# A change to a kernel

A Trainium2 kernel in Tile. Each change is traced through the code before it is run; then its result is given, and at the end why.

## The inputs

From the reference program:

~~~python
D_MODEL = 1024
BATCH = 1
SEQ = 2048
DEPTH = 1
CHUNK = 64
GROUP_W = 512
N_GROUPS = 3
D_MIX = N_GROUPS * GROUP_W
H_A = 4
DH_A = GROUP_W // H_A
CONV_K = 4
POOL_WINDOWS = (2, 4, 8, 16)
N_POOL = len(POOL_WINDOWS)
DC_B = GROUP_W // N_POOL
H_C = 4
DH_C = GROUP_W // H_C
N_MEM = 256
EPS = 1e-6
_SIZES = (2 * GROUP_W, GROUP_W, GROUP_W, GROUP_W, 2 * H_A, GROUP_W, GROUP_W, GROUP_W, GROUP_W)
N_IN = sum(_SIZES)
_OFFS = tuple(int(v) for v in np.cumsum(_SIZES)[:-1])
kernel_name = "hybrid_mlstm_pool_memattn_block"
_drawn_inputs = setup_inputs
def setup_inputs(seed: int = 0) -> dict:
    key = jax.random.key(seed)
    ks = jax.random.split(key, 16)
    nrm = jax.random.normal
    f32 = jnp.float32
    x = nrm(ks[0], (BATCH, SEQ, D_MODEL), f32)
    mem = nrm(ks[1], (BATCH, N_MEM, D_MODEL), f32)
    norm_g = 1.0 + 0.1 * nrm(ks[2], (DEPTH, D_MODEL), f32)
    w_in = nrm(ks[3], (DEPTH, D_MODEL, N_IN), f32) * D_MODEL ** -0.5
    b_i = 0.1 * nrm(ks[4], (DEPTH, H_A), f32)
    b_f = jnp.linspace(3.0, 6.0, H_A, dtype=f32)[None, :] + 0.1 * nrm(ks[5], (DEPTH, H_A), f32)
    b_gates = jnp.concatenate([b_i, b_f], axis=-1)
    conv_w = nrm(ks[6], (DEPTH, CONV_K, 2 * GROUP_W), f32) * CONV_K ** -0.5
    conv_b = 0.02 * nrm(ks[7], (DEPTH, 2 * GROUP_W), f32)
    mlstm_norm_g = 1.0 + 0.1 * nrm(ks[8], (DEPTH, GROUP_W), f32)
    pool_w = nrm(ks[9], (DEPTH, N_POOL, DC_B, DC_B), f32) * DC_B ** -0.5
    pool_scale = 1.0 + 0.1 * nrm(ks[10], (DEPTH, GROUP_W), f32)
    mem_norm_g = 1.0 + 0.1 * nrm(ks[11], (DEPTH, D_MODEL), f32)
    w_mem_kv = nrm(ks[12], (DEPTH, D_MODEL, 2 * GROUP_W), f32) * D_MODEL ** -0.5
    w_out = nrm(ks[13], (DEPTH, D_MIX, D_MODEL), f32) * D_MIX ** -0.5
    final_norm_g = 1.0 + 0.1 * nrm(ks[14], (D_MODEL,), f32)
    return {"x": x, "mem": mem, "norm_g": norm_g, "w_in": w_in, "b_gates": b_gates,
            "conv_w": conv_w, "conv_b": conv_b, "mlstm_norm_g": mlstm_norm_g,
            "pool_w": pool_w, "pool_scale": pool_scale, "mem_norm_g": mem_norm_g,
            "w_mem_kv": w_mem_kv, "w_out": w_out, "final_norm_g": final_norm_g}
def setup_inputs(seed=0):
    import zlib
    import numpy as np
    out = dict(_drawn_inputs(seed))
    spreads = {}
    factors = {'conv_b': 24.902, 'mem_norm_g': 8.0, 'mlstm_norm_g': 4.166, 'pool_scale': 4.37}
    for name, (base, spread) in spreads.items():
        noise = np.random.default_rng([zlib.crc32(name.encode()), seed]).standard_normal(out[name].shape)
        drawn = base * np.exp(spread * noise) if base else spread * noise
        out[name] = __import__('jax').numpy.asarray(drawn.astype(out[name].dtype))
    for name, factor in factors.items():
        out[name] = (out[name] * factor).astype(out[name].dtype)
    return out
~~~

## The kernel

This version passes the check below. Parts that the changes do not touch are left out, as marked.

~~~python
import math
from contextlib import ExitStack
import numpy as np
import concourse.bacc as bacc
import concourse.bass as bass
import concourse.tile as tile
from concourse import mybir
from concourse.bass_utils import run_bass_kernel_spmd
from concourse.masks import make_identity
F32 = mybir.dt.float32
F32R = mybir.dt.float32r
AF = mybir.ActivationFunctionType
ALU = mybir.AluOpType
AX = mybir.AxisListType
P = 128
SEQ = 2048
D = 1024
KD = D // P
NB = 4
BW = SEQ // NB
NT = SEQ // P
H = 4
GW = 512
NMEM = 256
MT = NMEM // P
KO = 3 * GW // P
WINS = (2, 4, 8, 16)
EPS = 1e-6
BIG = 1e30
SC = 1.0 / math.sqrt(P)
HL = 15
C_NG, C_MG, C_CW, C_CB, C_OG, C_RAT, NCOL = 0, 8, 16, 48, 56, 64, 128
FORMS = ("A11", "S2", "A12", "S1", "S3", "S4", "A22")
CH_ORDER = (("A11", "B11", "P", True), ("S2", "T2", "U", True), ("A12", "B21", "P", False),
            ("S1", "T1", "V", True), ("S3", "T3", "W", True), ("S4", "B22", "V", False), ("A22", "N4", "W", False))
TOK_ORDER = (("A11", "B11", "P", True), ("A12", "B21", "P", False), ("S2", "T2", "U", True),
             ("S1", "T1", "V", True), ("S3", "T3", "W", True), ("S4", "B22", "V", False), ("A22", "N4", "W", False))
def hybrid_block(tc, xT, xn, memT, wch, wuT, wtok, wgt, wkm, wvm, wo, pw, cols, bg, gf, out):
    nc = tc.nc
    V, A, G, T = nc.vector, nc.scalar, nc.gpsimd, nc.tensor
    dma = nc.sync.dma_start
    dma_out = nc.scalar.dma_start
    NC_ = NT * H
    def r32(t):
        return t.bitcast(F32)
    now = [0]
    due = []
    def later(n, fn):
        due.append((now[0] + n, fn))
    def tick():
        now[0] += 1
        ready = [f for t, f in due if t <= now[0]]
        due[:] = [(t, f) for t, f in due if t > now[0]]
        for f in ready:
            f()
    def flush():
        while due:
            tick()
    def pool(name, bufs=1, side="left"):
        cm = tc.tile_pool(name=name, bufs=bufs, side=side, reuse_waits="tile")
        return cm, cm.__enter__()
    def close(cm):
        cm.__exit__(None, None, None)
    with ExitStack() as outer:
        cp = outer.enter_context(tc.tile_pool(name="cp", bufs=1))
        dp = outer.enter_context(tc.tile_pool(name="dp", bufs=1, space=bass.MemoryType.DRAM))
        ps = outer.enter_context(tc.tile_pool(name="ps", bufs=2, space=bass.MemoryType.PSUM))
        def const(shape, name, dtype=F32):
            return cp.tile(shape, dtype, name=name, tag=name)
        def bank(shape, tag):
            return ps.tile(list(shape), F32, name=tag, tag=tag, bufs={"mm": 4}.get(tag, 2))
        col = const([P, NCOL], "col")
        ident = const([P, P], "ident")
        ones = const([P, P], "ones")
        mask = const([P, P], "mask")
# ... lines 76 to 78 left out
        ssq = const([P, NT], "ssq")
        rm = const([P, MT], "rm")
        gat = const([P, NT, 8], "gat")
        tcols = const([P, 3, NC_], "tcols")
# ... lines 83 to 88 left out
        d_qk = [dp.tile([P, 4, 8, P], F32, name=f"d_qk{b}", tag=f"d_qk{b}") for b in range(NB)]
        d_y = [dp.tile([P, 4, 8, P], F32, name=f"d_y{b}", tag=f"d_y{b}") for b in range(NB)]
        d_tok = [dp.tile([4, P, 3 * GW], F32, name=f"d_t{b}", tag=f"d_t{b}") for b in range(NB)]
        d_a = dp.tile([NC_, P], F32, name="d_a", tag="d_a")
        d_e = dp.tile([NC_, P], F32, name="d_e", tag="d_e")
        d_km = dp.tile([P, 2, H, NMEM], F32, name="d_km", tag="d_km")
        d_vm = dp.tile([P, 2, MT, GW], F32, name="d_vm", tag="d_vm")
        V.memset(ones, 1.0)
        V.memset(mhalf, -0.5)
        V.memset(halo, 0.0)
        make_identity(nc, ident)
        G.memset(mask, 0.0)
        G.affine_select(out=mask, in_=mask, compare_op=ALU.is_ge, fill=BIG, base=0,
                        pattern=[[1, P]], channel_multiplier=-1)
        xcm, xp = pool("xp", side="right")
        wcm, wb = pool("wb")
        ecm, ep = pool("ep")
        pools = {}
        def misc(shape, name, dtype=F32, tag=None, bufs=None):
            return pools["m"].tile(shape, dtype, name=name, tag=tag or name, bufs=bufs)
        def ev(name, dtype=F32, shape=(P, BW), tag=None):
            tag = tag or (name if name in ("s1", "u2") else "e")
            return ep.tile(list(shape), dtype, name=name, tag=tag, bufs=1 if tag == "e" else 2)
        def small(shape, name):
            return pools["m"].tile(shape, F32, name=name, tag="s" + "_".join(map(str, shape)), bufs=4)
        def xslot(i, shape, name, dtype=F32):
            return xp.tile(shape, dtype, name=name, tag=f"x{i}")
        def mm3(po, ah, al, bh, bl, first, last, pin=False):
            ins = T.matmul(po, ah, bh, start=first, stop=False, skip_group_check=True)
            if pin:
                tc.keep_in_program_order(ins)
            T.matmul(po, ah, bl, start=False, stop=False, skip_group_check=True)
            T.matmul(po, al, bh, start=False, stop=last, skip_group_check=True)
        def rsqrt_mean(dst, src, w, n):
            ms = small([P, 16], "ms")
            V.tensor_scalar(ms[:, :w], src, 1.0 / n, EPS, ALU.mult, ALU.add)
            G.tensor_tensor(dst, ms[:, :w], mhalf[:, :w], ALU.pow)
        def bcast(src_cols, w):
            dg = ev("dg", shape=(P, 4, P), tag="u2")
            for i in range(w):
                V.tensor_scalar(dg[:, i], ident, src_cols[:, i:i + 1], None, ALU.mult)
            pb = bank([P, 4, P], "aux")
            tc.keep_in_program_order(T.matmul(pb[:, :w], ones, dg[:, :w], start=True, stop=True))
            return pb[:, :w].rearrange("p a b -> p (a b)")
        xf = {}
        rbs = {}
        def make_y(s):
            return [[[misc([P, BW], f"y{i}{h}{k}") for k in range(4)] for h in range(2)] for i in range(2)]
        def load_y_raw(s, y, i, h):
            b = 2 * s + i
            for k in range(4):
                dma(y[i][h][k], xT[4 * h + k, :, b * BW:(b + 1) * BW])
        def scale_y(s, y, i, halves=(0, 1)):
            b = 2 * s + i
            if 0 in halves:
                rbs[b] = bcast(rt[:, 4 * b:4 * b + 4], 4)
            rb = rbs[b]
            for h in halves:
                for k in range(4):
                    g = col[:, C_NG + 4 * h + k:C_NG + 4 * h + k + 1]
                    V.scalar_tensor_tensor(y[i][h][k], y[i][h][k], g, rb, ALU.mult, ALU.mult)
        def x_split(f, srcs):
            fi = FORMS.index(f)
            xf[f] = []
            for k in range(4):
                t = xp.tile([P, 2, BW], F32R, name=f"x{f}_{k}", tag=f"x{4 * fi + k}")
                A.activation(t[:, 0], srcs[k], AF.Copy)
                V.tensor_tensor(t[:, 1], srcs[k], r32(t[:, 0]), ALU.subtract)
                xf[f].append(t)
        def x_steps(y):
            (a, b_), (c, d) = y
            e = [misc([P, BW], f"ye{k}") for k in range(4)]
            def each(eng, out, x0, x1, op):
                for k in range(4):
                    eng.tensor_tensor(out[k], x0[k], x1[k], op)
            return {
                "A11": lambda: x_split("A11", a),
                "A12": lambda: x_split("A12", b_),
                "pre": lambda: each(G, e, c, d, ALU.add),
                "S2": lambda: (each(V, c, a, c, ALU.subtract), each(V, a, e, a, ALU.subtract), x_split("S2", a)),
                "S1": lambda: x_split("S1", e),
                "S3": lambda: x_split("S3", c),
                "S4": lambda: (each(G, b_, b_, a, ALU.subtract), x_split("S4", b_)),
                "A22": lambda: x_split("A22", d),
            }
        NWF, NWR = 8, 4
        cache = {}
        class Quad:
            def __init__(self, kind, s, i):
                self.kind, self.s, self.i = kind, s, i
                self.tok = kind == "tok"
                self.order = TOK_ORDER if self.tok else CH_ORDER
                self.cost = 2 if self.tok else 1
                self.forms = {}
                self.held = {}
                self.raw = {}
                self.kept = not (self.tok and i == 0)
            def load(self, cols_=(0, 1)):
                if self.s and self.kept:
                    return
                B = self.raw
                if self.tok:
                    for j in range(2):
                        for h in range(2):
                            if f"B{h + 1}{j + 1}" in B or j not in cols_:
                                continue
                            t = wb.tile([P, 4, 256], F32, name="wr", tag="wr", bufs=4)
                            dma(t.rearrange("p a b -> p (a b)"), wtok[self.i, h, j])
                            B[f"B{h + 1}{j + 1}"] = t
                    return
                i = self.i
                js = {"qk": (2 * i, 2 * i + 1), "att": (12 + i, 16 + i), "pool": (None, 8 + i)}[self.kind]
                for j, ch in enumerate(js):
                    if ch is None:
                        u = wb.tile([P, D], F32, name="wr", tag="wr", bufs=4)
                        dma(u, wuT[i])
                        pwr = wb.tile([P, P], F32, name="pwr", tag="pwr")
                        dma(pwr, pw[:, i])
                    t = wb.tile([P, KD, P], F32, name="wr", tag="wr", bufs=4)
                    if ch is None:
                        for half in range(2):
                            pw_ = bank([P, 4, P], "aux")
                            for k in range(4):
                                o = (4 * half + k) * P
                                T.matmul(pw_[:, k], u[:, o:o + P], pwr, start=True, stop=True)
                            A.activation(t[:, 4 * half:4 * half + 4], pw_, AF.Copy)
                    else:
                        dma(t, wch[ch])
                    B[f"B1{j + 1}"], B[f"B2{j + 1}"] = t[:, 0:4], t[:, 4:8]
            def views(self, f, out):
                if self.tok:
                    self.forms[f] = [(out[k // 2][:, 0, k % 2], out[k // 2][:, 1, k % 2]) for k in range(4)]
                else:
                    self.forms[f] = [(out[0][:, 0, k], out[0][:, 1, k]) for k in range(4)]
            def slot(self, f):
                tag = "wf" if room["wf"] else "wr"
                room[tag] -= 1
                self.held.setdefault(f, []).append(tag)
                return wb.tile([P, 2, 2, 256] if self.tok else [P, 2, 4, P], F32R, name="wf", tag=tag, bufs={"wf": NWF, "wr": NWR}[tag])
            def prep(self, f):
                if self.s and self.kept:
                    out = []
                    for kept in cache[self.kind, self.i, f]:
                        t = self.slot(f)
                        dma(r32(t).rearrange("p a b c -> p (a b c)"), kept)
                        out.append(t)
                    self.views(f, out)
                    return
                B = self.raw
                if f == "T2":
                    G.tensor_tensor(B["B11"], B["B12"], B["B11"], ALU.subtract)
                    B["T1"] = B["B11"]
                    t2 = wb.tile([P, 4, 256 if self.tok else P], F32, name="wt2", tag="wt2", bufs=1)
                    V.tensor_tensor(t2, B["B22"], B["T1"], ALU.subtract)
                    B["T2"] = t2
                if f == "T3":
                    V.tensor_tensor(B["B12"], B["B22"], B["B12"], ALU.subtract)
                    B["T3"] = B["B12"]
                if f == "N4":
                    G.tensor_tensor(B["B21"], B["B21"], B["T2"], ALU.subtract)
                    B["N4"] = B["B21"]
                src = B[f]
                out, kept = [], []
                for kk in range(self.cost):
                    t = self.slot(f)
                    part = src[:, 2 * kk:2 * kk + 2] if self.tok else src
                    A.activation(t[:, 0], part, AF.Copy)
                    V.tensor_tensor(t[:, 1], part, r32(t[:, 0]), ALU.subtract)
                    out.append(t)
                    if self.kept:
                        n = f"d_{self.kind}{self.i}{f}{kk}"
                        d = dp.tile([P, D], F32, name=n, tag=n)
                        dma(d, r32(t).rearrange("p a b c -> p (a b c)"))
                        kept.append(d)
                cache[self.kind, self.i, f] = kept
                self.views(f, out)
        quads = []
        for s in range(2):
            rest = [x for i in range(4) for x in (("qk", i), ("pool", 3 - i))] + [("att", i) for i in range(4)]
            seq = [("tok", 0)] + rest + [("tok", 2), ("tok", 1)] if s == 0 else [("tok", 1), ("tok", 0)] + rest + [("tok", 2)]
            quads += [Quad(n, s, i) for n, i in seq]
        stream = [(q, f[1]) for q in quads for f in q.order]
        state = {"next": 0, "loaded": 0, "spare": False}
        room = {"wf": NWF, "wr": 0}
        last_raw = max(i for i, q in enumerate(quads) if not (q.s and q.kept))
        spare_from = stream[7 * last_raw + 7]
        def load_upto(q):
            while state["loaded"] <= quads.index(q):
                quads[state["loaded"]].load()
                state["loaded"] += 1
        def pump(only=None):
            while state["next"] < len(stream) if only is None else state["next"] < only:
                q, f = stream[state["next"]]
                if (q, f) == spare_from and not state["spare"]:
                    state["spare"] = True
                    room["wr"] += NWR
# ... lines 285 to 290 left out
                n = quads.index(q) + 1
                if n < len(quads) and f == ("N4" if q.tok else "T3"):
                    load_upto(quads[n])
        def used(q, f):
            for tag in q.held.pop(f):
                room[tag] += 1
            pump()
        def run_ch(q, d11, d12, d21, d22, done):
            banks = {}
            s1 = u2 = v = None
            for n, (xfm, wfm, acc, opens) in enumerate(q.order):
                if opens:
                    banks[acc] = bank([P, BW], "pt" if q.kind != "att" and acc in "UW" else "mm")
                pp = banks[acc]
                for k in range(4):
                    wh, wl = q.forms[wfm][k]
                    mm3(pp, wh, wl, xf[xfm][k][:, 0], xf[xfm][k][:, 1], opens and k == 0, k == 3, pin=q.kind == "att" and k == 0)
                if n == 0:
                    s1 = ev("s1")
                    A.activation(s1, pp, AF.Copy)
                elif n == 1:
                    u2 = ev("u2")
                    V.tensor_tensor(u2, pp, s1, ALU.add)
                elif n == 2:
                    if d11 is not None:
                        A.activation(d11, pp, AF.Copy)
                    done(0, pp)
                elif n == 3:
                    v = s1
                    V.tensor_tensor(v, pp, u2, ALU.add)
                elif n == 4:
                    V.tensor_tensor(d22, pp, v, ALU.add)
                    done(3, pp)
                elif n == 5:
                    V.tensor_tensor(d12, pp, u2, ALU.add)
                    done(1, pp)
                else:
                    V.tensor_tensor(d21, pp, u2, ALU.add)
                    done(2, pp)
                used(q, wfm)
                tick()
        def run_tok(q, step=None, pinned=False):
            n_, s = q.i, q.s
            func = (AF.Copy, AF.Sigmoid, AF.Silu)[n_]
            banks = {}
            s1, u2 = [None, None], [None, None]
            def store(t, i, j, bk):
                dma_out(d_tok[2 * s + i][2 * bk:2 * bk + 2, :, n_ * GW + 256 * j:n_ * GW + 256 * j + 256].rearrange("t p w -> p t w"),
                        t.rearrange("p (t w) -> p t w", t=2))
            for n, (xfm, wfm, acc, opens) in enumerate(q.order):
                if step is not None:
                    step(n)
                if opens:
                    tag = "mm" if acc in ("P", "V") else "pt"
                    banks[acc] = [bank([P, 2, 256], tag) for _ in range(2)]
                for bk in range(2):
                    pp = banks[acc][bk]
                    for r in range(2):
                        sl = slice((2 * bk + r) * P, (2 * bk + r + 1) * P)
                        for k in range(4):
                            wh, wl = q.forms[wfm][k]
                            xt = xf[xfm][k]
                            mm3(pp[:, r], xt[:, 0, sl], xt[:, 1, sl], wh, wl, opens and k == 0 and r == 0, k == 3,
                                pin=k == 0 and (opens and r == 1 or pinned and r == 0))
                    pf = pp.rearrange("p a b -> p (a b)")
                    if n == 0:
                        s1[bk] = ev("s1")
                        A.activation(s1[bk], pf, AF.Copy)
                    elif n == 1:
                        c11 = ev("c11", tag="u2")
                        A.activation(c11, pf, func)
                        store(c11, 0, 0, bk)
                    elif n == 2:
                        u2[bk] = ev("u2")
                        V.tensor_tensor(u2[bk], pf, s1[bk], ALU.add)
                    elif n == 3:
                        V.tensor_tensor(s1[bk], pf, u2[bk], ALU.add)
                    elif n == 4:
                        t = s1[bk]
                        V.tensor_tensor(t, pf, t, ALU.add)
                        if n_:
                            A.activation(t, t, func)
                        store(t, 1, 1, bk)
                    elif n == 5:
                        t = ev("c12", tag="s1")
                        V.tensor_tensor(t, pf, u2[bk], ALU.add)
                        if n_:
                            A.activation(t, t, func)
                        store(t, 0, 1, bk)
                    else:
                        t = u2[bk]
                        V.tensor_tensor(t, pf, t, ALU.add)
                        if n_:
                            A.activation(t, t, func)
                        store(t, 1, 0, bk)
                    if bk == 1:
                        used(q, wfm)
                    tick()
        def gates(s):
            g1, g2 = bank([P, BW], "aux"), bank([P, BW], "aux")
            gs = [ev(f"gs{i}", tag="u2") for i in range(2)]
            def prod(pp, f, wt, k0, first, last):
                for k in range(4):
                    w = wt[:, (k0 + k) * 16:(k0 + k) * 16 + P]
                    T.matmul(pp, w, xf[f][k][:, 0], start=first and k == 0, stop=False, skip_group_check=True)
                    T.matmul(pp, w, xf[f][k][:, 1], start=False, stop=last and k == 3, skip_group_check=True)
            prod(g1, "A11", wgp, 0, True, True)
            ga = ev("ga")
            V.tensor_copy(ga[0:16], g1[0:16])
            prod(g2, "S3", wgn, 0, True, False)
            prod(g1, "A12", wgp, 4, False, True)
            V.tensor_copy(gs[0][0:16], g1[0:16])
            prod(g2, "A22", wgp, 4, False, True)
            V.tensor_tensor(gs[1][0:16], g2[0:16], ga[0:16], ALU.add)
            def finish_gates():
                for i in range(2):
                    b = 2 * s + i
                    pg = bank([P, 4, 8], "aux")
                    for t in range(4):
                        T.matmul(pg[:, t], gs[i][0:16, t * P:(t + 1) * P], e16[0:16], start=True, stop=True)
                    V.tensor_tensor(gat[:, 4 * b:4 * b + 4], pg, bgb.unsqueeze(1).to_broadcast([P, 4, 8]), ALU.add)
            return finish_gates
        mhl = []
        def mem_load():
            pr = bank([P, MT], "pt")
            for i in range(4):
                raw = xslot(8 + i, [P, 2, NMEM], "mraw")
# ... lines 418 to 420 left out
                for q in range(2):
# ... lines 422 to 426 left out
                    A.activation(sq, raw[:, q], AF.Square)
                    for m in range(MT):
                        ins = T.matmul(pr[:, m:m + 1], sq[:, m * P:(m + 1) * P], ones[:, 0:1],
                                       start=k == 0 and m == 0, stop=k == KD - 1, skip_group_check=True)
                        tc.keep_in_program_order(ins)
            rsqrt_mean(rm, pr, MT, D)
        def square_rows(src, dst, slot):
            xr = xslot(slot, [P, D], "rows")
            dma(xr, src)
            A.activation(xr, xr, AF.Square, accum_out=dst)
        def block_rows(b):
            for t in range(4 * b, 4 * b + 4):
                square_rows(xn[t * P:(t + 1) * P], ssq[:, t:t + 1], (4, 5, 16, 17)[t % 4])
        nmw = [0]
        def mem_w(src, shape):
            n = nmw[0] % 2
            nmw[0] += 1
            raw = xslot(18 + n, shape, "mwraw")
            dma(raw, src)
            hi = xslot(20 + 2 * n, shape, "mwh", F32R)
            lo = xslot(21 + 2 * n, shape, "mwl", F32R)
            A.activation(hi, raw, AF.Copy)
            V.tensor_tensor(lo, raw, r32(hi), ALU.subtract)
            return hi, lo
        pkm = []
        def mem_k(h, W):
            pp = bank([P, NMEM], "mm")
            for k in range(KD):
                t = mhl[k // 2]
                mm3(pp, W[0][:, k], W[1][:, k], t[:, 0, k % 2], t[:, 1, k % 2], k == 0, k == KD - 1, pin=k == 0)
            pkm.append(pp)
        def mem_k_out(h):
            pp = pkm[h]
            raw = xslot(12 + h % 2, [P, NMEM], "kmt")
            V.tensor_tensor(raw, pp, rmb, ALU.mult)
            hl = xslot(14 + h % 2, [P, 2, NMEM], "kmhl", F32R)
            A.activation(hl[:, 0], raw, AF.Copy)
            V.tensor_tensor(hl[:, 1], raw, r32(hl[:, 0]), ALU.subtract)
            dma_out(d_km[:, :, h], r32(hl))
        pvm = []
        def mem_v(q, W):
            if q == 0:
                pvm.extend(bank([P, GW], "aux") for _ in range(MT))
            for i in range(MT):
                for kk in range(2):
                    k = 2 * q + kk
                    sl = slice(i * P, (i + 1) * P)
                    mm3(pvm[i], mhl[q][:, 0, kk, sl], mhl[q][:, 1, kk, sl], W[0][:, kk], W[1][:, kk], k == 0, k == KD - 1, pin=kk == 0)
            if q == 3:
                for i in range(MT):
                    raw = xslot(20 + i, [P, GW], "vmt")
                    V.tensor_scalar(raw, pvm[i], rm[:, i:i + 1], None, ALU.mult)
# ... lines 479 to 487 left out
        W = [mem_w(wkm[0], [P, KD, P])]
# ... lines 489 to 495 left out
        scale_y(0, y, 0, (0,))
        xs["A11"]()
        pump(2)
        mem_k(1, W[1])
        load_y_raw(0, y, 0, 1)
        scale_y(0, y, 0, (1,))
        xs["A12"]()
        block_rows(1)
        rsqrt_mean(rt[:, 4:8], ssq[:, 4:8], 4, D)
        load_y_raw(0, y, 1, 0)
        rmb = misc([P, NMEM], "rmb")
        Wv = []
        V.tensor_tensor(e16[0:16], ident[0:16, 0:8], ident[0:16, 8:16], ALU.add)
        V.memset(r32(wgp[:, KD * 16:]), 0.0)
        V.memset(r32(wgn[:, 4 * 16:]), 0.0)
# ... lines 511 to 517 left out
        def first(n):
            if n == 1:
                A.activation(rmb, bcast(rm, MT), AF.Copy)
                mem_k_out(0)
                mem_k_out(1)
# ... lines 523 to 526 left out
                load_upto(quads[0])
            elif n == 2:
                scale_y(0, y, 1)
                xs["pre"]()
                Wv.append(mem_w(wvm[0], [P, 2, GW]))
            elif 3 <= n < 7:
                if n == 3:
                    mem_k(3, W[3])
# ... lines 535 to 537 left out
                if n < 5:
                    Wv.append(mem_w(wvm[n - 1], [P, 2, GW]))
            for m, f in ((3, "S2"), (5, "S1"), (6, "S3"), (7, "S4"), (10, "A22")):
                if n == m:
                    xs[f]()
# ... lines 543 to 548 left out
        def conv_tiles():
            return ([misc([P, 3 + 2 * BW], "text", bufs=2) for _ in range(2)],
                    [misc([P, 2 * BW], "cacc", bufs=2) for _ in range(2)])
        def conv(q, tiles=None):
# ... lines 553 to 563 left out
                def tap(i):
                    V.scalar_tensor_tensor(c, t[:, i:i + 2 * BW], w(i), c, ALU.mult, ALU.add)
                def end():
                    A.activation(c, c, AF.Silu)
                    for i in range(2):
                        dma_out(d_qk[2 * s + i][:, :, jj, :], c[:, i * BW:(i + 1) * BW].rearrange("p (a b) -> p a b", a=4))
# ... lines 570 to 572 left out
            def done(n, pp):
                if n == 1:
                    later(1, lambda: finish_ch(1))
                if n == 2:
                    later(1, lambda: finish_ch(0))
            run_ch(q, ts[0][:, 3:3 + BW], ts[1][:, 3:3 + BW], ts[0][:, 3 + BW:], ts[1][:, 3 + BW:], done)
        def row_norms(t):
            xr = misc([P, D], "xnr")
            dma(xr, xn[t * P:(t + 1) * P])
            A.activation(xr, xr, AF.Square, accum_out=ssq[:, t:t + 1])
        def gate_stats():
            fg, ig = gat[:, :, H:2 * H], gat[:, :, 0:H]
            lf, u1, u2, igc = (small([P, NT, H], n) for n in ("lf", "u1", "u2", "igc"))
            e1, w1, l1, w2 = (small([P, NC_], n) for n in ("e1", "w1", "l1", "w2"))
            fl2 = lambda t: t.rearrange("p a b -> p (a b)")
# ... lines 588 to 596 left out
            V.tensor_tensor(l1, l1, w2, ALU.add)
            V.tensor_scalar(u2, fg, 0.0, None, ALU.min)
            V.tensor_tensor(fl2(lf), fl2(u2), l1, ALU.subtract)
            V.tensor_copy(igc, ig)
            gts = [misc([NC_, 8, P], f"gts{i}", tag="usum", bufs=2) for i in range(2)]
# ... lines 602 to 604 left out
            mpc, nal = small([P, 1], "mpc"), small([P, 1], "nal")
            def s1():
                for dst, t in ((igT, igc), (lfT, lf)):
                    pt = bank([NC_, P], "aux")
                    T.transpose(pt, fl2(t), ident)
                    V.tensor_copy(dst, pt)
                V.tensor_tensor_scan(bT, ones[:NC_], lfT, 0.0, ALU.mult, ALU.add)
                V.tensor_tensor(aT, igT, bT, ALU.subtract)
                V.tensor_tensor_scan(cm, ones[:NC_], aT, -3e38, ALU.mult, ALU.max)
            def s2():
                pt = bank([1, 2, NC_], "aux")
                T.matmul(pt[:, 0], bT[:, P - 1:P], ident[:NC_, :NC_], start=True, stop=True)
                T.matmul(pt[:, 1], cm[:, P - 1:P], ident[:NC_, :NC_], start=True, stop=True)
                V.tensor_copy(rows[:, 0:2], pt)
                V.tensor_tensor(gm, gm, bL, ALU.add)
# ... lines 620 to 642 left out
            def s4():
                pt = bank([P, 3, NC_], "aux")
                for i, t in enumerate((aT, wT, fl)):
                    T.transpose(pt[:, i], t, ident[:NC_, :NC_])
                V.tensor_copy(tcols, pt)
            for i, f in enumerate((s1, s2, s3, s4)):
                later(3 * i + 3, f)
        def emit_y(slot, b, pp, z):
            V.tensor_tensor(z, pp, z, ALU.mult)
            dma(d_y[b][:, :, slot, :], z.rearrange("p (a b) -> p a b", a=4))
        def attend(h, b, src, z):
            qh = misc([P, BW], "qh", F32R, bufs=2)
            ql = misc([P, BW], "ql", F32R, bufs=2)
            A.activation(qh, src, AF.Copy)
            V.tensor_tensor(ql, src, r32(qh), ALU.subtract)
            pes, pts, tt = [], [], []
            def scores(half):
                pS = bank([P, 2, NMEM], "aux")
                for i in range(2):
                    sl = slice((2 * half + i) * P, (2 * half + i + 1) * P)
                    mm3(pS[:, i], qh[:, sl], ql[:, sl], kv["k"][h][:, 0], kv["k"][h][:, 1], True, True)
                nm = small([P, 2], "nmx")
                V.tensor_reduce(nm, pS, AX.X, ALU.max)
                V.tensor_scalar(nm, nm, -SC, None, ALU.mult)
                pe = misc([P, 2, NMEM], "pe", bufs=2)
                sm = small([P, 2], "smx")
                for i in range(2):
                    A.activation(pe[:, i], pS[:, i], AF.Exp, scale=SC, bias=nm[:, i:i + 1], accum_out=sm[:, i:i + 1])
                V.reciprocal(sm, sm)
                for i in range(2):
                    V.tensor_scalar(pe[:, i], pe[:, i], sm[:, i:i + 1], None, ALU.mult)
                pes.append(pe)
            def transposes(half):
                if half == 0:
                    pts.extend(bank([P, BW], "pt") for _ in range(MT))
                for m in range(MT):
                    for i in range(2):
                        o = (2 * half + i) * P
                        T.transpose(pts[m][:, o:o + P], pes[half][:, i, m * P:(m + 1) * P], ident)
                if half == 1:
                    for m in range(MT):
                        th = misc([P, BW], "th", F32R, bufs=2)
                        tl = misc([P, BW], "tl", F32R, bufs=2)
                        A.activation(th, pts[m], AF.Copy)
                        V.tensor_tensor(tl, pts[m], r32(th), ALU.subtract)
                        tt.append((th, tl))
            def pv():
                po = bank([P, BW], "aux")
                sl = slice(h * P, (h + 1) * P)
                for m in range(MT):
                    mm3(po, kv["vmh"][:, m, sl], kv["vml"][:, m, sl], tt[m][0], tt[m][1], m == 0, m == MT - 1)
                emit_y(4 + h, b, po, z)
            later(2, lambda: scores(0))
            later(3, lambda: scores(1))
            later(5, lambda: transposes(0))
            later(6, lambda: transposes(1))
            later(8, pv)
        def attention(q):
            s, h = q.s, q.i
            zs = [misc([P, BW], "z", bufs=3) for _ in range(2)]
            q1 = ev("q1")
            def done(n, pp):
                if n == 0:
                    attend(h, 2 * s, pp, zs[0])
                elif n == 1:
                    A.activation(zs[0], zs[0], AF.Silu)
                elif n == 3:
                    A.activation(zs[1], zs[1], AF.Silu)
                else:
                    attend(h, 2 * s + 1, q1, zs[1])
            run_ch(q, None, zs[0], q1, zs[1], done)
        def pooling(q):
            s, g = q.s, q.i
            win = WINS[g]
            L = 2 * BW
            u = misc([P, HL + L], "uext")
            z = misc([P, L], "zb")
            if s == 0:
                G.memset(u[:, 0:HL], 0.0)
            else:
                G.tensor_copy(u[:, 0:HL], uhalo[:, g, 0:HL])
            def sums():
                if s == 0:
                    G.tensor_copy(uhalo[:, g, 0:HL], u[:, L:L + HL])
                cur = [u]
                def add(step):
                    src = cur[0]
                    t = misc([P, HL + L], "usum", bufs=2)
                    o = HL - (win - 2 * step)
                    V.tensor_tensor(t[:, o:], src[:, o:], src[:, o - step:HL + L - step], ALU.add)
                    cur[0] = t
                def diff():
                    src = cur[0]
                    if s == 0:
                        V.tensor_tensor(src[:, HL:HL + 16], src[:, HL:HL + 16], col[:, C_RAT + 16 * g:C_RAT + 16 * g + 16], ALU.mult)
                    p = src[:, HL:]
                    V.scalar_tensor_tensor(p, p, 1.0 / win, u[:, HL:], ALU.mult, ALU.subtract)
                def end():
                    V.tensor_tensor(z, cur[0][:, HL:], z, ALU.mult)
                    for i in range(2):
                        dma_out(d_y[2 * s + i][:, :, g, :], z[:, i * BW:(i + 1) * BW].rearrange("p (a b) -> p a b", a=4))
# ... lines 744 to 747 left out
                later(n + 1, end)
            def half(i):
                t = halves[0]
                a = HL + i * BW
                V.tensor_tensor(t[:, a:a + BW], u[:, a:a + BW], u[:, a - 1:a - 1 + BW], ALU.add)
                if s == 0 and i == 0:
                    V.tensor_tensor(t[:, HL:HL + 16], t[:, HL:HL + 16], col[:, C_RAT + 16 * g:C_RAT + 16 * g + 16], ALU.mult)
                V.scalar_tensor_tensor(t[:, a:a + BW], t[:, a:a + BW], 1.0 / win, u[:, a:a + BW], ALU.mult, ALU.subtract)
                def out():
                    zi = z[:, i * BW:(i + 1) * BW]
                    V.tensor_tensor(zi, t[:, a:a + BW], zi, ALU.mult)
                    dma_out(d_y[2 * s + i][:, :, g, :], zi.rearrange("p (a b) -> p a b", a=4))
                later(4, out) if i == 0 else out()
            halves = [misc([P, HL + L], "usum", bufs=2)] if g == 0 else None
            def done(n, pp):
                if g == 0 and n == 0:
                    later(1, lambda: half(0))
                if g == 0 and n == 2:
                    if s == 0:
                        G.tensor_copy(uhalo[:, g, 0:HL], u[:, L:L + HL])
                    half(1)
                    return
                if n == 1:
                    A.activation(z[:, 0:BW], z[:, 0:BW], AF.Silu)
                elif n == 3:
                    A.activation(z[:, BW:], z[:, BW:], AF.Silu)
                elif n == 2:
                    later(1, sums)
            run_ch(q, u[:, HL:HL + BW], z[:, 0:BW], u[:, HL + BW:], z[:, BW:], done)
        def row_norms(t):
            xr = misc([P, D], "xnr")
            dma(xr, xn[t * P:(t + 1) * P])
            A.activation(xr, xr, AF.Square, accum_out=ssq[:, t:t + 1])
        def mixed_stage(s):
            kcm[0], kp = pool(f"kp{s}")
            kv["k0"] = kp.tile([P, 2, NMEM], F32R, name="k0", tag="k0")
            dma_out(r32(kv["k0"]), d_km[:, :, 0])
            mcm, pools["m"] = pool(f"m1{s}")
            tiles = conv_tiles()
# ... lines 787 to 790 left out
            for i in range(4):
                conv(next(it), tiles if i == 0 else None)
                if not s:
                    row_norms(8 + 2 * i)
                    row_norms(9 + 2 * i)
                pooling(next(it))
            if not s:
                rsqrt_mean(rt[:, 8:16], ssq[:, 8:16], 8, D)
            flush()
            close(mcm)
        def attention_stage(s, step=None):
            mcm, pools["m"] = pool(f"m2{s}")
            kmhl = misc([P, 2, H - 1, NMEM], "kmhl", F32R)
            vmhl = misc([P, 2, MT, GW], "vmhl", F32R)
            dma_out(r32(kmhl), d_km[:, :, 1:])
            dma_out(r32(vmhl), d_vm)
            kv["k"] = [kv["k0"]] + [kmhl[:, :, h] for h in range(H - 1)]
            kv["vmh"], kv["vml"] = vmhl[:, 0], vmhl[:, 1]
            for _ in range(4):
                attention(next(it))
# ... lines 811 to 813 left out
            close(kcm[0])
        kv = {}
        kcm = [None]
        mixed_stage(0)
# ... lines 818 to 826 left out
        def turn(n):
            if n == 0:
                scale_y(1, y, 0)
                scale_y(1, y, 1)
                xs["pre"]()
            else:
                f = TOK_ORDER[n - 1][0]
                xf.clear()
                xs[f]()
                new.update(xf)
                xf.clear()
                xf.update(old)
# ... lines 839 to 849 left out
        def prep_wo(i):
            k = korder[i]
            wl = xp.tile([P, D], F32R, name=f"wol{k}", tag=f"x{wslots[i] + 1}")
            woh[k] = xp.tile([P, D], F32R, name=f"woh{k}", tag=f"x{wslots[i]}")
            if i < 8:
                raw = xp.tile([P, D], F32, name="woraw", tag=f"x{2 - 2 * (i % 2)}")
            else:
                raw = wb.tile([P, D], F32, name="woraw", tag="wr", bufs=4)
# ... lines 858 to 867 left out
        def load_y(c):
            b, cc = divmod(c, 4)
            yraw[c] = (fp if c % 2 else xp).tile([P, 8, P], F32, name="yr", tag="yr" if c % 2 else "x0")
            dma(yraw[c], d_y[b][:, cc])
        def split_y(c):
            yr = yraw.pop(c)
            yh = xp.tile([P, 8, P], F32R, name="ybh", tag=f"x{1 + c % 2}")
            yl = (fp if c % 2 else xp).tile([P, 8, P], F32R, name="ybl", tag="ybl" if c % 2 else "x3")
            A.activation(yh, yr, AF.Copy)
            G.tensor_tensor(yl, yr, r32(yh), ALU.subtract)
            ybs[c] = yh, yl
        def last_step(n):
            if n == 2:
                load_y(0)
                split_y(0)
            elif n > 2:
                prep_wo(2 * n - 6)
                prep_wo(2 * n - 5)
# ... lines 886 to 894 left out
        def out_k(c, i, ys, cols_=(0, 1)):
            k = korder[i]
            yh, yl = (t[:, k - 4] if k >= 4 else t[:, k] for t in ys)
            ops = ((yh, woh[k]), (yh, wol[k]), (yl, woh[k]))
            seq = [(p_, n) for p_ in range(3) for n in cols_]
            if i == 0:
                seq.sort(key=lambda t: t[1])
            for p_, n in seq:
                l, w = ops[p_]
                T.matmul(outs[c][n], l, w[:, n * 512:(n + 1) * 512], start=i == 0 and p_ == 0, stop=i == KO - 1 and p_ == 2)
        load_y(1)
        load_y(2)
        split_y(1)
        gfb = fp.tile([P, D], F32, name="gfb", tag="gfb")
# ... lines 909 to 911 left out
        def st(shape, name, dtype=F32):
            return sp.tile(shape, dtype, name=name, tag=name)
        loaded, yas = {}, {}
        def load_chunk(c, dma=nc.sync.dma_start):
# ... lines 916 to 924 left out
            if c < NV:
                vts.append(sp.tile([P, H, P + 1], F32, name=f"vt{c}", tag=f"vt{c}", bufs=1))
# ... lines 927 to 932 left out
        def cell(c):
# ... lines 934 to 936 left out
            if c == 2:
                tc.keep_in_program_order(mk)
            Dm = st([P, H, P], "Dm")
            for h in range(H):
                A.activation(Dm[:, h], Ab[:, h], AF.Exp, scale=-1.0, bias=aS[:, c * H + h:c * H + h + 1])
            if c > 0:
                mk = G.tensor_tensor(Eb, qk[:, 0:H], Eb, ALU.mult)
                if (c == 2):
                    tc.keep_in_program_order(mk)
            Co, Cw = Cn[(c + 1) % 2], Cn[c % 2]
            kw = sp.tile([P, H, P], F32, name="kw", tag="kw")
            hh = st([P, H, P], "hh")
            pN = []
            def s_scores():
                pS = bank([P, H, P], "aux")
                for h in range(H):
                    T.matmul(pS[:, h], qk[:, H + h], qk[:, h], start=True, stop=True)
                V.tensor_tensor(Dm, pS, Dm, ALU.mult)
            def s_kt():
                pK = bank([P, H, P], "aux")
                for h in range(H):
                    T.transpose(pK[:, h], qk[:, H + h], ident)
                V.tensor_tensor(kw, pK, wS[:, hs].unsqueeze(2).to_broadcast([P, H, P]), ALU.mult)
            def s_num(half):
                pN.append(bank([P, 2, 256], "pt"))
                for i in range(2):
                    h = 2 * half + i
                    if c > 0:
                        T.matmul(pN[half][:, i, 0:P + 1], Eb[:, h], Co[:, h], start=True, stop=False)
                    T.matmul(pN[half][:, i, 0:P + 1], Dm[:, h], vt[:, h], start=c == 0, stop=True)
            def s_kv(half):
                pC = bank([P, 2, 256], "aux")
                for i in range(2):
                    T.matmul(pC[:, i, 0:P + 1], kw[:, 2 * half + i], vt[:, 2 * half + i], start=True, stop=True)
                for i in range(2):
                    h = 2 * half + i
                    if c == 0:
                        V.tensor_copy(Cw[:, h], pC[:, i, 0:P + 1])
                    else:
                        V.scalar_tensor_tensor(Cw[:, h], Co[:, h], decay[:, c * H + h:c * H + h + 1],
                                               pC[:, i, 0:P + 1], ALU.mult, ALU.add)
            def s_h():
                rec = st([P, H], "rec")
                for half in range(2):
                    d = pN[half][:, :, P]
                    rh = rec[:, 2 * half:2 * half + 2]
                    V.tensor_scalar(rh, d, -1.0, None, ALU.mult)
                    V.tensor_tensor(rh, rh, d, ALU.max)
# ... lines 985 to 995 left out
            def s_y():
                pY = bank([P, H, P], "aux")
                for h in range(H):
                    T.transpose(pY[:, h], hh[:, h], ident)
                yh = st([P, H, P], "yah", F32R)
                yl = st([P, H, P], "yal", F32R)
                A.activation(yh, pY, AF.Copy)
                V.tensor_tensor(yl, pY, r32(yh), ALU.subtract)
                yas[c] = yh, yl
# ... lines 1005 to 1007 left out
            def nums():
                s_num(0)
                s_num(1)
                s_h()
# ... lines 1012 to 1016 left out
        def finish(c, xr):
# ... lines 1018 to 1022 left out
            for n in range(2):
                sl = slice(n * 512, (n + 1) * 512)
                V.tensor_tensor(xo[:, sl], outs[c][n], xr[:, sl], ALU.add)
                A.activation(xr[:, sl], xo[:, sl], AF.Square, scale=1.0 / math.sqrt(D), accum_out=fs[:, n:n + 1])
                if last:
                    V.tensor_tensor(xg[:, sl], xo[:, sl], gfb[:, sl], ALU.mult)
            V.tensor_scalar(fs[:, 2:3], fs[:, 0:1], fs[:, 1:2], EPS, ALU.add, ALU.add)
            G.tensor_tensor(fs[:, 3:4], fs[:, 2:3], mhalf[:, 0:1], ALU.pow)
            if last:
                for n in range(2):
                    sl = slice(n * 512, (n + 1) * 512)
                    V.tensor_scalar(xo[:, sl], xg[:, sl], fs[:, 3:4], None, ALU.mult)
                    dma(out[c * P:(c + 1) * P, sl], xo[:, sl])
            else:
                V.scalar_tensor_tensor(xo, xo, fs[:, 3:4], gfb, ALU.mult, ALU.mult)
                dma(out[c * P:(c + 1) * P], xo)
        NV = 3
# ... lines 1040 to 1042 left out
        Cn = [sp.tile([P, H, P + 1], F32, name=f"Cn{i}", tag=f"Cn{i}", bufs=1) for i in range(2)]
# ... lines 1044 to 1048 left out
        for c in range(NT):
            xr = st([P, D], "xr")
            dma(xr, xn[c * P:(c + 1) * P])
            if c + 1 < NT:
                outs[c + 1] = [bank([P, 512], "mm") for n in range(2)]
                for i in range(8):
# ... lines 1055 to 1057 left out
                    tick()
                    if i == 1 and c + 2 < NT:
                        split_y(c + 2)
                        if c + 3 < NT:
                            load_y(c + 3)
                    if i == 5 and c + 2 < NT:
                        load_chunk(c + 2)
                while c not in yas or (c == NT - 2 and due):
                    tick()
                for i in range(8, KO):
# ... lines 1068 to 1083 left out
    def chtile(w, c0):
        return w[:, c0:c0 + P].reshape(KD, P, P).transpose(1, 0, 2).reshape(P, D)
    chs = [j * P for j in range(8)] + [o + j * P for o in (3080, 3592, 4104) for j in range(4)]
    wch = np.stack([chtile(win, c) for c in chs]).reshape(20, P, KD, P)
    def moving(w, nk):
        kk = w.shape[0] // P // nk
        return w.reshape(kk, nk, P, w.shape[1]).transpose(0, 2, 1, 3).reshape(kk, P, nk * w.shape[1])
# ... lines 1091 to 1108 left out
def kernel(**inputs):
    arrays = {f"in_{n}_dram": a for n, a in _layout(inputs).items()}
    nc = bacc.Bacc("TRN2", target_bir_lowering=False, num_devices=1, dynamic_dma_scratch_size=1024)
    args = [nc.dram_tensor(n, a.shape, mybir.dt.from_np(a.dtype), kind="ExternalInput").ap() for n, a in arrays.items()]
    out = nc.dram_tensor("out_0_dram", (SEQ, D), F32, kind="ExternalOutput").ap()
    with tile.TileContext(nc, schedule_with_timeline_sim=True) as tc:
        hybrid_block(tc, *args, out)
    r = run_bass_kernel_spmd(nc, [arrays], core_ids=[0])
    return r.results[0]["out_0_dram"].reshape(1, SEQ, D)
~~~

## The check

Each version is built for the chip and then run in the instruction-level simulator with its race detector on. The run must end, and the outputs must be finite and agree with the reference within bounds. A version can fail by a data race, a semaphore race, a deadlock, NaN or inf, wrong values, a read of memory that it has not written, or a refusal by the build. The simulator fills memory that was never written with NaN and refuses most reads of bytes that still belong to an earlier tile. Tile gives a tile its slot at its first write; tiles of one tag take their slots in the order in which the code first writes them, while other ready work may be reordered; a deadlock over slots is found when the kernel is built.

## Change 1, to the kernel above

~~~diff
--- before.py
+++ after.py
@@ -678,7 +678,9 @@
                 for m in range(MT):
                     for i in range(2):
                         o = (2 * half + i) * P
-                        T.transpose(pts[m][:, o:o + P], pes[half][:, i, m * P:(m + 1) * P], ident)
+                        ins = T.transpose(pts[m][:, o:o + P], pes[half][:, i, m * P:(m + 1) * P], ident)
+                        if h == H - 1 and m == i == 0:
+                            tc.keep_in_program_order(ins)
                 if half == 1:
                     for m in range(MT):
                         th = misc([P, BW], "th", F32R, bufs=2)
@@ -690,7 +692,8 @@
                 po = bank([P, BW], "aux")
                 sl = slice(h * P, (h + 1) * P)
                 for m in range(MT):
-                    mm3(po, kv["vmh"][:, m, sl], kv["vml"][:, m, sl], tt[m][0], tt[m][1], m == 0, m == MT - 1)
+                    mm3(po, kv["vmh"][:, m, sl], kv["vml"][:, m, sl], tt[m][0], tt[m][1], m == 0, m == MT - 1,
+                        pin=h == H - 1)
                 emit_y(4 + h, b, po, z)
             later(2, lambda: scores(0))
             later(3, lambda: scores(1))
~~~

### Trace

1. The hunks in order.
 - Hunk 1, in `transposes(half)`: the first transpose of each half (m = i = 0) is kept in program order when `h == H - 1`, that is h = 3. It touches PSUM tag "pt" (`pts`, two tiles), SBUF `pe` and `ident`.
 - Hunk 2, in `pv`: `pin=h == H - 1` goes to `mm3` for m = 0 and m = 1. It touches PSUM tag "aux" (`po`) and SBUF `kv["vmh"]`, `kv["vml"]`, `th`, `tl`.
 - No shape, index, operand or buffer count alters.

2. Operands and names. `T.transpose` is assigned to `ins`, as `mm3` already does with `T.matmul`. `pin` is an existing parameter of `mm3`. The bytes read and written stay the same, so values cannot move. Only order edges on the tensor engine are new.

3. Other kept tensor instructions near h = 3. In `run_ch`, `pin=q.kind == "att" and k == 0` keeps the first matmul of each form; those banks are "mm", since the tag is "pt" only for `q.kind != "att"`. In `run_tok`, `pin=k == 0 and (opens and r == 1 or pinned and r == 0)` keeps the r = 1 matmul of every opening form, whatever `pinned` is. Its banks for U and W are "pt".

4. Clock for attention(3). Let `now` be B on entry. Each form ends with one `tick()`.
 - Form n = 2 calls `done(0, pp)` at now = B+2. The first attend has scores at B+4 and B+5, transposes at B+7 and B+8, and `pv` at B+10.
 - Form n = 6 calls `done(2, pp)` at now = B+6. The second attend has scores at B+8 and B+9, transposes(0) at B+11, transposes(1) at B+12, and `pv` at B+14.
 - The last tick of `run_ch` is B+7, so the rest fires under whatever ticks next.

5. What ticks next? `seq` puts ("tok", 2) after the att quads in both passes. The lines of `attention_stage` after the four `attention(next(it))` calls are left out, so whether a flush comes before the tok quad is not printed. The printed `step=None` parameter of `attention_stage` matches `run_tok(q, step=None, ...)` and has no printed use in the stage, which points to the tok quad running there with the queue still full.

6. First attend under that order. transposes(0) fires at B+7, before the tok quad, and transposes(1) at B+8, after n = 0, bk = 0 on "mm". Nothing in "pt" lies between them. Is the previous head's use in the way? Head 2's second attend fires at B+4 and B+5, and its evacuations are ahead in the code. This pair closes.

7. Second attend. `run_tok` ticks once per bk: n = 0 gives B+8 and B+9; n = 1 gives B+10 and B+11.
 - At B+11 transposes(0) first-writes `pts[0]` and `pts[1]`. `bank` gives "pt" 2 bufs, so both slots are taken.
 - Then n = 2, ("S2", "T2", "U", True): `tag = "mm" if acc in ("P", "V") else "pt"`, two more "pt" tiles. bk = 0 writes its bank, and the r = 1, k = 0 matmul is kept.
 - Only after that comes tick B+12, which issues transposes(1), with the new kept transpose.

8. Can U's first bank get a slot? The slot is freed only after all accessors of `pts[0]` or `pts[1]`: the half 1 transposes, then `A.activation(th, pts[m], AF.Copy)` and `V.tensor_tensor(tl, pts[m], ...)`. All lie in transposes(1). Before the change those transposes were unkept and could be issued ahead of U's matmuls. Now the half 1 transpose with m = i = 0 must follow U's kept r = 1 matmul. That matmul waits for a slot; the slot waits for the transpose; the transpose waits for the matmul. A cycle.

9. Could U take a slot earlier, before transposes(0)? No: tiles of one tag are first written in code order, and `pts` comes first. The cycle thus does not depend on the schedule.

10. The pins in `pv`. The first `pv` comes at B+10, after scores at B+8 and B+9 on "aux". Their evacuations (the max and Exp reads) are already in the code ahead of it and need no later kept instruction. The second comes at B+14 with the tok quad on "mm" and "pt". No cycle is seen in "aux".

11. Weighing. Values, operands and space are unaffected. The fault met first is the slot cycle of step 8 in the first pass, certain if the tok quad follows the last attention without a flush, which the left-out lines make likely but do not show. The build should find it as a deadlock over "pt" slots.

Verdict before the run: it deadlocks (chance of passing: 14 in 100).

### Result

The version deadlocked.

~~~text
DeadlockException: Deadlock detected!
Tile pt_3757 (needed by I-3759, InstMatmult from kernel.py::117) is waiting for a slot of tag 'pt' (without tag= or offset=, a tile's tag is its name) of pool 'ps' (bufs=2); all of that tag's slots are held by pt_3751, pt_3752.
Tile wf_3824 (needed by I-3825, InstActivation from kernel.py::255) is waiting for a slot of tag 'wf' (without tag= or offset=, a tile's tag is its name) of pool 'wb' (bufs=8); all of that tag's slots are held by wf_3472, wf_3477, wf_3542, wf_3547, wf_3651, wf_3656, wf_3741, wf_3746.
Tile wr_3840 (needed by I-3841, InstDMACopy from kernel.py::196) is waiting for a slot of tag 'wr' (without tag= or offset=, a tile's tag is its name) of pool 'wb' (bufs=4); all of that tag's slots are held by wr_3163, wr_3834, wr_3836, wr_3838.
If the tiles on a line above must be live at the same time, raise bufs= for their tag or give some of them another tag.
  line 1117, in kernel: with tile.TileContext(nc, schedule_with_timeline_sim=True) as tc:
~~~

## Trying a fix

Step 8 found this cycle: pt_3751 and pt_3752 are the second attend's `pts`, and pt_3757 is U's first bank, wanted by I-3759 in `mm3`. The half 1 transposes must stay free to issue ahead; half 0 and `pv` can stay kept.

~~~diff
--- before.py
+++ after.py
@@ -680,5 +680,5 @@
                         o = (2 * half + i) * P
                         ins = T.transpose(pts[m][:, o:o + P], pes[half][:, i, m * P:(m + 1) * P], ident)
-                        if h == H - 1 and m == i == 0:
+                        if h == H - 1 and half == m == i == 0:
                             tc.keep_in_program_order(ins)
                 if half == 1:
~~~

The half 1 transposes can again issue ahead of U's kept matmul, so the `th` and `tl` reads free both "pt" slots. The kept half 0 transpose takes its slots before U in code order, and the first `pv` comes before U too, so it can free the `th` and `tl` slots. The remaining risk is a kept `pv` in "aux" among the tok matmuls or left-out steps. Counts, space and values are unchanged, so passing is likely. Chance of passing: 84 in 100.

The patched version passed the check.

The run confirms that the kept half 0 transposes and the two `pv` pins are safe together in the check; the patched version was not run on a chip. It cures the fault but gives up both half 1 pins. "The half 1 transposes must stay free" is too wide: only the second `attend` has U opening between its halves. Dropping the pin there alone would also break this cycle; that was not tried.

## Why change 1 failed

The rule that decides comes from Tile: a tile waits for a slot of its tag until a holder is released, and here the kept half 1 transpose cannot pass U's bk = 0 matmuls, which the code places before it on the tensor engine. Before the change the half 1 transposes were not kept, so they could go ahead of U's matmuls although the code places them later.

Step 8 leaves one point open: `pts[1]` cannot free first. Its half 1 transposes are not kept, but its `th` is first written after that of `pts[0]`, as tiles of one tag are first written in code order.

On a chip. The build stops while the instructions are being ordered, so no program exists and nothing reaches a chip.

The trace in hindsight. The verdict was right. Step 8 decided it, on the ticks of step 7.

Step 5 rested on left-out lines of `attention_stage` for the absence of a flush. The message bears it out: the four numbers between pt_3752 and pt_3757 fit the four half 0 transposes, so U's banks come before the half 1 transposes, which a flush would have put first. Step 11's first pass is supported too: the blocked raw load and the `InstActivation` split after these transposes fit s = 0, as kept quads in s = 1 reload by DMA. Step 10's view of the "aux" pins is borne out by the patched version, which keeps both `pv` pins and passes.

To carry over. When a deferred instruction is pinned to program order, list the instructions on its engine that the code places before it and that it must now follow, and check whether any of them needs, itself or through what it waits for, a slot that the pinned instruction must help to free.
